# A change to a kernel

A Trainium2 kernel in raw Bass. Each change is traced through the code before it is run; then its result is given, and at the end why.

## The inputs

From the reference program:

~~~python
D_MODEL = 1024
BATCH = 1
SEQ = 512
DEPTH = 2
N_MIXERS = 2
MIX_WIDTH = D_MODEL
X_WIDTH = D_MODEL // 4
N_X_HEADS = 4
X_HEAD_DIM = X_WIDTH // N_X_HEADS
SEQ_MIX_WIDTH = MIX_WIDTH - X_WIDTH
LIN_HEAD_DIM = 128
N_LIN_HEADS = SEQ_MIX_WIDTH // LIN_HEAD_DIM
CONV_WIDTH = 4
CHUNK = 64
SB_HEAD_DIM = 64
N_SB_HEADS = SEQ_MIX_WIDTH // SB_HEAD_DIM
SB_BLOCK = 128
N_MEM = 256
D_FF = 4 * D_MODEL
EPS = 1e-6
N_A_LAYERS = (DEPTH + 1) // 2
N_B_LAYERS = DEPTH // 2
IN_A = 4 * SEQ_MIX_WIDTH + 2 * N_LIN_HEADS + X_WIDTH
IN_B = 3 * SEQ_MIX_WIDTH + X_WIDTH
DEPTH_2 = 1
HG_HEADS = 8
HG_DK = 128
HG_DV = D_MODEL // HG_HEADS
HG_KW = HG_HEADS * HG_DK
HG_VW = HG_HEADS * HG_DV
HG_CHUNK = 32
CONV_WIDTH_2 = D_MODEL
CONV_K = 31
IN_SIZES = (HG_KW, HG_KW, HG_VW, HG_VW, CONV_WIDTH_2, CONV_WIDTH_2, D_MODEL, D_MODEL)
IN_SPLITS = tuple(int(s) for s in np.cumsum(IN_SIZES)[:-1])
N_IN = sum(IN_SIZES)
PEER_HEADS = 8
PEER_NKEYS = 128
PEER_EXPERTS = PEER_NKEYS * PEER_NKEYS
def setup_inputs(seed=0):
    out = dict(first_inputs(seed))
    for name, value in second_inputs(seed + 1).items():
        if name != "x":
            out[name + "_2"] = value
    return out
def setup_inputs(seed=0):
    import zlib
    import numpy as np
    out = dict(_drawn_inputs(seed))
    spreads = {}
    factors = {'mem_norm': 3.521,
     'dt_bias_a': 8.0,
     'ada_b_2': 7.698,
     'norm1_g_2': 8.0,
     'lb_logits_2': 3.765,
     'hg_norm_g_2': 8.0,
     'conv_b_2': 64.0,
     'conv_ln_g_2': 64.0,
     'conv_ln_b_2': 64.0,
     'norm2_g_2': 40.023,
     'final_g_2': 7.812}
    for name, (base, spread) in spreads.items():
        noise = np.random.default_rng([zlib.crc32(name.encode()), seed]).standard_normal(out[name].shape)
        drawn = base * np.exp(spread * noise) if base else spread * noise
        out[name] = jnp.asarray(drawn.astype(out[name].dtype))
    for name, factor in factors.items():
        out[name] = (out[name] * factor).astype(out[name].dtype)
    return out
~~~

## The kernel

This version passes the check below. Parts that the changes do not touch are left out, as marked.

~~~python
from contextlib import ExitStack
import concourse.bass as bass
from concourse import mybir
F32 = mybir.dt.float32
F32R = mybir.dt.float32r
U32 = mybir.dt.uint32
ALU = mybir.AluOpType
ACT = mybir.ActivationFunctionType
AX_X = mybir.AxisListType.X
P = 128
SEQ = 512
D = 1024
DT = D // P
# ... lines 14 to 21 left out
LH = MW // P
# ... lines 23 to 30 left out
HH = 8
# ... lines 32 to 36 left out
RING = 4
# ... lines 38 to 43 left out
class Tile:
    def __init__(self, sem, n, bank, use):
        self.sem, self.n, self.bank, self.use = sem, n, bank, use
# ... lines 47 to 49 left out
        self.slot, self.load, self.before = slot, load, before
        self.then = None
def build(nc, a, out):
    ctx = ExitStack()
    with ctx:
# ... lines 55 to 59 left out
        X = sb("residual", [P, DT, SEQ])
        with nc.sbuf_tensor("split_normed", [P, DT, SEQ], F32R) as split_H:
# ... lines 62 to 65 left out
        with nc.sbuf_tensor("split_arena", [P, ARENA], F32R) as split_arena:
# ... lines 67 to 91 left out
        sqb = sb("squares", [P, 2, SEQ])
        rstd = sb("rstd", [P, 2, SEQ])
        small6 = sb("head_scalars", [LH, 2])
        psum = [ctx.enter_context(nc.psum_tensor(f"bank{i}", [P, 512], F32)) for i in range(8)]
# ... lines 96 to 103 left out
        def region(off, tiles, width=SEQ):
            return arena[:, off:off + tiles * width].rearrange("p (t n) -> p t n", n=width)
        landed = [sem(f"weights_landed{i}") for i in range(RING)]
        half_done = sem("half_unit_done")
        psum_full = sem("psum_full")
        bank_out = [sem(f"bank_read{i}") for i in range(8)]
# ... lines 110 to 119 left out
        def aux(bank):
            count["aux"] += 1
            uses[bank] += 1
            return Tile(psum_full, count["aux"], bank, uses[bank])
# ... lines 124 to 149 left out
        def column_units(w, first, n, ada=False):
            us = []
# ... lines 152 to 159 left out
        norms = [aux(4)]
# ... lines 161 to 176 left out
        def split_units(us):
            for u in us:
                u.split = split_halves[0]
                split_halves[0] += 2
# ... lines 181 to 208 left out
        for g in range(LH // GH):
            d = {"prep": [[aux(4 * (j % 2) + b) for b in range(4)] for j in range(GH)], "X": [], "TX": [], "UX": []}
            for lv in range(LEVELS):
                d["X"].append([aux(2 * j) for j in range(GH)])
# ... lines 213 to 247 left out
        norms.append(aux(4))
# ... lines 249 to 267 left out
        norms.append(aux(4))
# ... lines 269 to 281 left out
        split_units(wide_units)
        ln_mean, ln_var = aux(5), aux(4)
        yb_units, yb_tiles = column_units(a["w_b_2"][0], 0, D // UNIT_N)
        zg_units, zg_tiles = [], []
        hg = []
        for h in range(HH):
            if h % 2 == 0:
                zg_units.append(unit(k_major(w2)[:, :, Z_G + P * h:Z_G + P * (h + 2)]))
            zg_tiles.append(half_tile(zg_units[-1], h % 2, h % 4))
            e = {"diag": aux(6)}
            if h:
                hg[h - 1]["kv"] = aux(6)
            e["lv"] = [aux(4 + lv % 2) for lv in range(LEVELS)]
            if h:
                hg[h - 1]["o"] = aux(7)
            e["kturn"], e["vturn"] = aux(6), aux(7)
            hg.append(e)
        hg[HH - 1]["kv"], hg[HH - 1]["o"] = aux(6), aux(7)
        zga_units, zga_tiles = column_units(w2, Z_GA, D // UNIT_N)
# ... lines 301 to 308 stand in the diff
        for g in range(PH // SG):
            for j in range(SG * g, SG * (g + 1)):
                pq_units.append(unit(wq[:, :, UNIT_N * j:UNIT_N * (j + 1)], slots=2))
                pq_tiles += [half_tile(pq_units[-1], h, (2 * j + h) % 4) for h in range(2)]
            if g == 0:
                tok_turns = [[aux(2 * (n % 2) + i) for i in range(2)] for n in range(TT)]
# ... lines 315 to 323 left out
        norms.append(aux(4))
# ... lines 325 to 350 left out
        def split_region(off, tiles, width=SEQ):
            return split_arena[:, off:off + tiles * width].rearrange("p (t n) -> p t n", n=width)
        mlp_w = [split_arena[:, i * HALVES * 1024:(i + 1) * HALVES * 1024].rearrange("p (s n) -> p s n", n=1024) for i in range(2)]
        M_HID = 2 * HALVES * 1024
        hid_hi, hid_lo = [split_region(M_HID + i * QT * SEQ, QT) for i in range(2)]
        in_hi, in_lo = [split_region(M_HID + (2 * QT + i * DT) * SEQ, DT) for i in range(2)]
# ... lines 357 to 371 left out
        PAD = CONV_B - 1
        glu = arena[:, 0:DT * (SEQ + PAD)].rearrange("p (t n) -> p t n", n=SEQ + PAD)
        yb_f = region(0, DT)
        A2 = DT * (SEQ + PAD)
        hq_f, hk_f, hb_f, hv_f = [region(A2 + i * DT * SEQ, DT) for i in range(4)]
        F2 = A2 + 4 * DT * SEQ
        hs_f = region(F2, 8)
        h_dif, h_pair, h_score = [hs_f[:, 2 * i:2 * i + 2, :] for i in range(3)]
# ... lines 380 to 386 stand in the diff
        pq_f = region(0, HP)
        key_rows = arena[:, F2:F2 + HP * P].rearrange("p (i d) -> p i d", d=P)
        rows = arena[:, HP * SEQ:HP * SEQ + GATHER * D].rearrange("p (s d) -> p s d", d=D)
        keys_t, score_s = ring[:, 2, :], ring[:, 3, :]
        work_a, work_b = [memk[:, i, :, :].rearrange("p t n -> p (t n)") for i in range(2)]
        h_tok = Y[:, :, :].rearrange("p a n -> p (a n)").rearrange("p (t d) -> p t d", d=D)
        y_acc = H[:, :, :].rearrange("p a n -> p (a n)").rearrange("p (t d) -> p t d", d=D)
        tk = sqb[:, :, :].rearrange("p a n -> p (a n)")
# ... lines 395 to 441 left out
        split_ready = sem("weight_split_ready")
        in_high = sem("input_high_ready")
        in_split = sem("input_split_ready")
# ... lines 445 to 447 left out
        mix_ready = sem("mix_ready")
# ... lines 449 to 468 left out
        merged = sem("merged_ready")
# ... lines 470 to 488 left out
        def full(eng, t):
            eng.wait_ge(t.sem, t.n)
        def have(eng, t):
            eng.wait_ge(bank_out[t.bank], t.use)
        def free(pe, t):
            if t.use > 1:
                pe.wait_ge(bank_out[t.bank], t.use - 1)
        pre_mlp = [2, 4]
        class Chain:
            def __init__(self, eng, s):
                self.eng, self.s, self.n = eng, s, 0
# ... lines 500 to 503 left out
            def link(self, ins):
                self.eng.wait_ge(self.s, self.mark(ins))
            def wait(self, n):
                self.eng.wait_ge(self.s, n)
# ... lines 508 to 513 left out
        def f32(ap):
            return ap.bitcast(F32)
        def blk(ap, n):
            return ap[:, n * P:(n + 1) * P]
        def raw(u):
            return ring[:, u.slot, :].rearrange("p (k n) -> p k n", n=UNIT_N)
# ... lines 520 to 539 left out
        def _(sp):
            sp.dma_start(x_rows, a["x"].rearrange("o (t p) d -> p (o t) d", p=P)).then_inc(s_x, 16)
            sp.dma_start(mem_rows, a["mem"].rearrange("o (t p) d -> p (o t) d", p=P)).then_inc(s_mem, 16)
            def load(u):
                if u.before:
                    sp.wait_ge(half_done, 2 * (u.before.u + 1))
                sp.dma_start(ring[:, u.slot, 0:u.src.shape[1] * u.cols].rearrange("p (k n) -> p k n", n=u.cols),
                             u.src).then_inc(landed[u.slot], 16)
            def load_mlp(l):
                up, down = k_major(a["w_up"][l]), k_major(a["w_down"][l])
                with sp.Fori(0, QUARTERS) as i:
                    for j, u in enumerate(mlps[l]["units"]):
                        src = (up[:, :, bass.ds(i * (4 * UNIT_N) + j * UNIT_N, UNIT_N)] if j < 4 else
                               down[:, bass.ds(i * QT, QT), (j - 4) * UNIT_N:(j - 3) * UNIT_N])
                        sp.wait_ge(half_done, i * 16 + 2 * (u.before.u + 1))
                        sp.dma_start(ring[:, u.slot, :].rearrange("p (k n) -> p k n", n=UNIT_N),
                                     src).then_inc(landed[u.slot], 16)
            for u in units[:mlps[0]["first"]]:
                load(u)
            load_mlp(0)
            for u in units[mlps[0]["first"] + 8 * QUARTERS:mlps[1]["first"]]:
                load(u)
# ... lines 562 to 568 stand in the diff
                load(u)
            for n in range(TT):
                have(sp, out_turn[n][0])
                have(sp, out_turn[n][1])
                sp.dma_start(out[0, n * P:(n + 1) * P, :], h_tok[:, n, :]).then_inc(stored, 16)
            sp.wait_ge(stored, 16 * TT)
        @block.gpsimd
        def _(pool):
# ... lines 577 to 581 left out
            def select(t, pattern, op, base, cm, fill):
                return pool.affine_select(out=t, in_=t, pattern=pattern, compare_op=op, fill=fill, base=base,
# ... lines 584 to 595 left out
            ch.link(pool.iota(iota_i[:], [[1, TOPK]], base=0, channel_multiplier=0))
            pool.tensor_copy(iota16[:], iota_i[:]).then_inc(s_const, 1)
            def scale_modulation(layer):
                for u in ada_units:
                    if u.layer == layer:
                        pool.wait_ge(landed[u.slot], 16 * u.load)
# ... lines 602 to 604 left out
            for g, d in enumerate(delta):
                for lv in range(LEVELS):
                    for j in range(GH):
                        if lv == 0:
                            have(pool, d["prep"][j][3])
                        else:
                            full(pool, d["X"][lv - 1][j])
# ... lines 612 to 615 left out
            def split_half(u, h, w, waits, at):
                part = raw(u)[:, :, h * P:(h + 1) * P]
                hi, lo = [x[:, (u.split + h) % w[0].shape[1], :].rearrange("p (k n) -> p k n", n=P) for x in w]
                for s_, v in waits:
                    pool.wait_ge(s_, v)
                pool.tensor_tensor(hi, part, bc_mid(ones[:], DT), ALU.mult).then_inc(split_hi, 1)
                pool.wait_ge(split_hi, at)
                pool.tensor_tensor(lo, part, f32(hi), ALU.subtract).then_inc(split_ready, 1)
            for l in range(DEPTH):
                if l:
                    scale_modulation(l)
                with pool.Fori(0, QUARTERS) as i:
                    for u in mlps[l]["units"]:
                        for h in range(2):
                            split_half(u, h, mlp_w, ((landed[u.slot], i * 32 + 16 * u.load),
                                                     (half_done, i * 16 + 2 * u.u + h + 1 - HALVES)),
                                       i * 16 + u.split + h + 1)
            for u in wide_units:
                for h in range(2):
                    split_half(u, h, wide_w, ((landed[u.slot], 16 * u.load), (half_done, 2 * u.u + h - 1)), u.split + h + 1)
            pool.wait_ge(cum_ready, 1)
            for h in range(HH):
                for lv in range(LEVELS):
# ... lines 639 to 643 left out
                        pool.wait_ge(h_pairs, r - 1 if lv >= 2 else h * LEVELS)
                    mid = b[:, :, half - 1:half].to_broadcast([P, SEQ // (2 * half), half])
                    pool.tensor_tensor(dif[:, :, 0:half], mid, b[:, :, 0:half], ALU.subtract)
                    pool.tensor_tensor(dif[:, :, half:], b[:, :, half:], mid, ALU.subtract).then_inc(h_sub, 1)
                if h:
# ... lines 649 to 654 stand in the diff
                for table in (a["peer_u_2"][0], a["peer_v_2"][0]):
                    if phase % 2 == 0 and n:
                        pool.wait_ge(odd_free, PH + n * NE // 2)
                    with pool.Fori(0, PH // 2) as i:
                        pool.wait_ge(pass_done, i * 9 + (phase * 36 + 1))
                        pool.wait_ge(id_ready, i + (n * (PH // 2) + 1))
                        pool.tensor_tensor(gate_pass[:], zeros[:, 0:1], zeros[:, 0:1], ALU.add).then_inc(pass_done, 1)
                        for half in range(2):
# ... lines 663 to 665 left out
                            for k in range(TOPK):
                                if k % 4 == 0:
# ... lines 668 to 673 left out
                                    pool.tensor_tensor(gate_pass[:], zeros[:, 0:1], zeros[:, 0:1], ALU.add).then_inc(
# ... lines 675 to 680 left out
        def _(pe):
            nrm = [0]
            def norm_sum(t, width=SEQ, sq=None):
                i = nrm[0]
                nrm[0] += 1
                free(pe, t)
                for k in range(DT):
                    pe.wait_ge(sq_ready, DT * i + k + 1)
                    m = pe.matmul(psum[t.bank][:, 0:width], ones[:], sq[:, k, :] if sq is not None else
                                  sqb[:, k % 2, 0:width], start=k == 0, stop=k == DT - 1)
                    if k < DT - 1:
                        m.then_inc(sq_used, 1)
                    else:
                        m.then_inc(psum_full, 1)
            def block_of(u, k, c, n=P):
                return ring[:, u.slot, k * u.cols + c:k * u.cols + c + n]
            def project(us, tiles, rhs, width=SEQ, ready=None):
                for j, u in enumerate(us):
                    pe.wait_ge(landed[u.slot], 16 * u.load)
                    for h in range(2):
                        t = tiles[2 * j + h]
                        free(pe, t)
                        for k in range(DT):
                            if ready and j == 0 and h == 0:
                                ready(k)
                            m = pe.matmul(psum[t.bank][:, 0:width], block_of(u, k, h * P), rhs[:, k, :],
                                          start=k == 0, stop=k == DT - 1)
                        m.then_inc(half_done, 1)
                    modulation(u.then)
            def modulation(u):
# ... lines 711 to 714 left out
                if c == 0:
                    free(pe, t)
                pe.wait_ge(mod_sum, u.ada + 1)
                for h in range(2):
                    pe.matmul(psum[t.bank][:, c + h:c + h + 1], mod_part[:, u.ada % 2, h * P:(h + 1) * P], ones[:, 0:1],
                              start=True, stop=True).then_inc(half_done, 1)
# ... lines 721 to 723 left out
            def turn(t, parts):
                free(pe, t)
# ... lines 726 to 731 left out
            def cross_attention(l):
                c = cross[l]
                q, kk, vv = memq_of[l], memk[:, l], memv[:, l]
                def scores(x):
                    r = slice((x % 2) * XD, (x % 2) * XD + XD)
                    for b in range(2):
                        t = c["sc"][x][b]
                        free(pe, t)
# ... lines 740 to 761 left out
            def head_sums(tiles, base):
                for i, t in enumerate(tiles):
                    free(pe, t)
                    pe.wait_ge(hs_ready, base + i + 1)
                    pe.matmul(psum[t.bank][:], ones[:], sqb[:, i % 2, :], start=True, stop=True).then_inc(psum_full, 1)
            def split_product(u, h, w, t, a_hi, a_lo, ready):
                hi, lo = [x[:, (u.split + h) % w[0].shape[1], :].rearrange("p (k n) -> p k n", n=P) for x in w]
                for k in range(DT):
                    ready(k)
                    pe.matmul(psum[t.bank][:], hi[:, k, :], a_hi[:, k, :], start=k == 0, stop=False)
                    pe.matmul(psum[t.bank][:], lo[:, k, :], a_hi[:, k, :], start=False, stop=False)
                    m = pe.matmul(psum[t.bank][:], hi[:, k, :], a_lo[:, k, :], start=False, stop=k == DT - 1)
                m.then_inc(half_done, 1)
            def mlp(l):
                m = mlps[l]
                with pe.Fori(0, QUARTERS) as i:
                    for j, u in enumerate(m["units"]):
                        up = j < 4
                        a_hi, a_lo = (in_hi, in_lo) if up else (hid_hi, hid_lo)
                        for h in range(2):
                            t = (m["up_tiles"] if up else m["down_tiles"])[2 * (j % 4) + h]
                            pe.wait_ge(split_ready, i * 16 + u.split + h + 1)
                            pe.wait_ge(bank_out[t.bank], i * 4 + (t.use - 1))
                            def ready(k):
                                if j == 0 and h == 0:
                                    pe.wait_ge(in_split, DT * l + k + 1)
# ... lines 788 to 804 left out
            for l in range(DEPTH):
                uk, uv = kv_units[l]
                project([uk], key_tiles[l], mem_n, NMEM, normed if l == 0 else None)
                pe.wait_ge(landed[uv.slot], 16 * uv.load)
                for n in range(2):
# ... lines 810 to 814 left out
                    m.then_inc(half_done, 1)
# ... lines 816 to 819 left out
            pe.wait_ge(landed[head_unit.slot], 16 * head_unit.load)
            for h, t in enumerate(head_tiles):
# ... lines 822 to 825 left out
                m.then_inc(half_done, 1)
# ... lines 827 to 927 left out
            def mixed(l):
                def ready(k):
                    if k < MT:
                        if l == 0:
                            pe.wait_ge(mix_ready, k + 1)
# ... lines 933 to 938 left out
                return ready
            project(out_units[0], out_tiles[0], H, ready=mixed(0))
            norm_sum(post[0], sq=branch_sq)
            norm_sum(mlps[0]["norm"])
            mlp(0)
            norm_sum(norms[2])
            project(sq_units, sq_tiles, H, ready=normed)
            for j, u in enumerate(sv_units):
                pe.wait_ge(landed[u.slot], 16 * u.load)
                for h in range(2):
                    t = sv_tiles[2 * j + h]
                    free(pe, t)
# ... lines 951 to 954 left out
                    m.then_inc(half_done, 1)
                modulation(u.then)
            project(memq_units[1], memq_tiles[1], H)
            pre[0] += 1
            cross_attention(1)
            def stick_scores(h):
                r = slice((h % 2) * SD, (h % 2) * SD + SD)
                for j, t in enumerate(stick[h]["z"]):
                    free(pe, t)
# ... lines 964 to 968 left out
            for h in range(SH):
# ... lines 970 to 972 left out
                for j, t in enumerate(stick[h]["sum"]):
                    pe.wait_ge(soft_ready, TT * (h + 1))
                    free(pe, t)
# ... lines 976 to 980 left out
                free(pe, t)
# ... lines 982 to 987 left out
            project(out_units[1], out_tiles[1], H, ready=mixed(1))
            norm_sum(post[1], sq=branch_sq)
            norm_sum(mlps[1]["norm"])
            mlp(1)
            norm_sum(norms[3])
            for j, (u, h) in enumerate((u, h) for u in wide_units for h in range(2)):
                t = (glu_tiles + zf_tiles + zq_tiles + zi_tiles + zgb_tiles)[j]
                pe.wait_ge(split_ready, u.split + h + 1)
                free(pe, t)
                split_product(u, h, wide_w, t, split_H, wide_lo,
                              lambda k: pe.wait_ge(in_split, DEPTH * DT + k + 1) if j == 0 else None)
            free(pe, ln_mean)
# ... lines 1000 to 1003 left out
            norm_sum(ln_var)
            project(yb_units, yb_tiles, Y, ready=lambda k: pe.wait_ge(ln_out, k + 1))
            def hgrn_kv(h):
                t = hg[h]["kv"]
                free(pe, t)
                have(pe, hg[h]["kturn"])
                have(pe, hg[h]["vturn"])
# ... lines 1011 to 1013 left out
            def hgrn_out(h):
                t = hg[h]["o"]
                free(pe, t)
                pe.wait_ge(h_qd, h + 1)
                have(pe, hg[h]["kv"])
                have(pe, hg[h]["lv"][LEVELS - 1])
                for n in range(TT):
                    if n:
                        pe.matmul(blk(psum[t.bank], n), blk(h_state, n - 1), blk(hq_f[:, h, :], n), start=True, stop=False)
                    m = pe.matmul(blk(psum[t.bank], n), blk(hv_f[:, h, :], n), blk(h_score[:, h % 2, :], n), start=n == 0,
                                  stop=True)
                m.then_inc(psum_full, 1)
            for t in zq_tiles + zi_tiles:
                have(pe, t)
# ... lines 1028 to 1039 stand in the diff
                    m = pe.matmul(blk(psum[t.bank], n), blk(hk_f[:, h, :], n), blk(hq_f[:, h, :], n), start=True, stop=True)
                m.then_inc(psum_full, 1)
# ... lines 1042 to 1047 stand in the diff
                    for n in range(TT):
# ... lines 1049 to 1054 stand in the diff
                turn(hg[h]["kturn"], [blk(h_kdec, n) for n in range(TT)])
                turn(hg[h]["vturn"], [blk(hv_f[:, h, :], n) for n in range(TT)])
            hgrn_kv(HH - 1)
            hgrn_out(HH - 1)
# ... lines 1059 to 1070 stand in the diff
                for x in pq_tiles[4 * i:4 * i + 4]:
                    have(pe, x)
                for j in range(4):
                    m = pe.matmul(blk(psum[t.bank], j), blk(pq_f[:, 4 * i + j, :], n), blk(keys_t, 4 * i + j), start=True,
                                  stop=True)
                m.then_inc(psum_full, 1)
            for t in key_turn:
                have(pe, t)
            for g in range(PH // SG):
                project(pq_units[SG * g:SG * (g + 1)], pq_tiles[2 * SG * g:2 * SG * (g + 1)], H, ready=normed if g == 0 else None)
# ... lines 1081 to 1089 left out
            for n in range(TT):
                for t in row_sums[n]:
                    free(pe, t)
# ... lines 1093 to 1111 left out
            norm_sum(norms[5])
# ... lines 1113 to 1119 left out
        def _(act):
# ... lines 1121 to 1128 left out
            def norm_scale(t, src, ready, width=SEQ, scale=1.0 / D, sq=None):
                i = nrm[0]
                nrm[0] += 1
                for k in range(DT):
                    ready(act, k)
                    if k >= 2 and sq is None:
                        act.wait_ge(sq_used, (DT - 1) * i + k - 1)
                    act.activation(sqb[:, k % 2, 0:width] if sq is None else sq[:, k, :], src[:, k, :],
                                   ACT.Square).then_inc(sq_ready, 1)
                full(act, t)
                act.activation(rstd[:, 0, 0:width], psum[t.bank][:, 0:width], ACT.Ln, bias=eps[:, 0:1],
                               scale=scale).then_inc(bank_out[t.bank], 1)
                have(act, t)
                act.activation(rstd[:, 0, 0:width], rstd[:, 0, 0:width], ACT.Exp, scale=-0.5).then_inc(rstd_ready, 1)
            def head_scale(tiles, base, src, scale, ready=None, tail=None):
                def finish(i):
                    t = tiles[i]
                    full(act, t)
                    if i >= 2:
                        act.wait_ge(hn_out, base + i - 1)
# ... lines 1149 to 1152 left out
                for i in range(len(tiles)):
                    if ready:
                        ready(i)
                    act.activation(sqb[:, i % 2, :], src[:, i, :], ACT.Square).then_inc(hs_ready, 1)
                    if i:
                        finish(i - 1)
                finish(len(tiles) - 1)
            def take(t, dst, func=ACT.Copy, width=SEQ, rows=slice(0, P)):
# ... lines 1161 to 1175 left out
            def branch_out(tiles, t):
                def ready(eng, k):
# ... lines 1178 to 1180 left out
            def mlp(l):
                m = mlps[l]
                for k in range(DT):
                    act.wait_ge(norm_out, DT * pre_mlp[l] + k + 1)
                    act.activation(in_hi[:, k, :], H[:, k, :], ACT.Copy).then_inc(in_high, 1)
                with act.Fori(0, QUARTERS) as i:
                    for j, t in enumerate(m["up_tiles"]):
                        act.wait_ge(up_ready, i * QT + (FT * l + j + 1))
                        act.wait_ge(t.sem, i * 16 + t.n)
                        act.activation(sqb[:, j % 2, :], psum[t.bank][:], ACT.Relu).then_inc(bank_out[t.bank], 1)
                        act.wait_ge(bank_out[t.bank], i * 4 + t.use)
                        act.activation(sqb[:, j % 2, :], sqb[:, j % 2, :], ACT.Square).then_inc(relu_ready, 1)
                def added(eng, k):
                    t = m["down_tiles"][k]
                    eng.wait_ge(bank_out[t.bank], t.use + 4 * (QUARTERS - 1))
                norm_scale(m["post"], Y, added, sq=branch_sq)
            upd = [0]
            def residual(eng, k):
                eng.wait_ge(x_ready, DT * (upd[0] - 1) + k + 1)
# ... lines 1200 to 1257 left out
            for n, st in enumerate(scan):
                for g in range(2):
                    t = st["o"][g]
                    full(act, t)
                    act.activation(q_f[:, g * GH:(g + 1) * GH, n * P:(n + 1) * P], psum[t.bank][:, 0:GH * P].rearrange(
                        "p (h c) -> p h c", c=P), ACT.Copy).then_inc(bank_out[t.bank], 1)
# ... lines 1264 to 1270 left out
            for i, t in enumerate(sq_tiles):
                full(act, t)
                dst, s = (sq_f[:, i, :], SD ** -0.5) if i < MT else (sk_f[:, i - MT, :], 1.0)
                act.activation(dst, psum[t.bank][:], ACT.Copy, scale=s).then_inc(bank_out[t.bank], 1)
            for i, t in enumerate(sv_tiles):
                full(act, t)
                j, h = divmod(i, 2)
                act.activation(sv_tok[:, 2 * h:2 * h + 2, j * UNIT_N:(j + 1) * UNIT_N],
                               psum[t.bank][:].rearrange("p (t w) -> p t w", w=UNIT_N), ACT.Copy).then_inc(bank_out[t.bank], 1)
# ... lines 1280 to 1311 left out
            norm_scale(mlps[1]["norm"], X, residual)
# ... lines 1313 to 1317 left out
            norm_scale(norms[3], X, residual)
            for k in range(DT):
                act.wait_ge(norm_out, DT * (DEPTH * 2 + 1) + k + 1)
                act.activation(split_H[:, k, :], sqb[:, k % 2, :], ACT.Copy).then_inc(in_high, 1)
            for j in range(DT // 2):
                for h in range(2):
# ... lines 1324 to 1327 left out
                    act.activation(sqb[:, h, :], psum[t.bank][:], ACT.Sigmoid).then_inc(bank_out[t.bank], 1)
            for k, t in enumerate(zf_tiles):
                take(t, hb_f[:, k, :], ACT.Sigmoid)
            for k, t in enumerate(zq_tiles):
                take(t, hq_f[:, k, :])
# ... lines 1333 to 1335 left out
            for k, t in enumerate(zgb_tiles):
                take(t, yb_f[:, k, :], ACT.Sigmoid)
            full(act, ln_mean)
            act.activation(rstd[:, 1, :], psum[ln_mean.bank][:], ACT.Copy, scale=1.0 / D).then_inc(bank_out[ln_mean.bank], 1)
            log_exp_table()
            norm_scale(ln_var, Y, lambda eng, k: eng.wait_ge(centered, k + 1))
# ... lines 1342 to 1351 left out
            for h in range(HH):
                e = hg[h]
# ... lines 1354 to 1356 left out
                if h:
                    take(hg[h - 1]["o"], hq_f[:, h - 1, :])
                act.wait_ge(h_sub, (h + 1) * (LEVELS + 1))
                act.activation(h_kdec, h_kdec, ACT.Exp)
                if h:
                    have(act, hg[h - 1]["kv"])
                act.activation(h_eb, hb_f[:, h, :], ACT.Exp).then_inc(h_tail, 1)
                if h:
                    full(act, hg[h - 1]["kv"])
                take(e["kturn"], h_kdt)
                take(e["vturn"], hv_f[:, h, :])
                take(zg_tiles[h], Y[:, h, :])
            take(hg[HH - 1]["o"], hq_f[:, HH - 1, :])
            for t in zg_tiles:
                have(act, t)
            act.activation(Y[:, :, :], Y[:, :, :], ACT.Silu).then_inc(gate2_ready, 1)
            for k, t in enumerate(zga_tiles):
# ... lines 1374 to 1382 stand in the diff
                if g == 0:
                    for n in range(TT):
                        for i in range(2):
                            take(tok_turns[n][i], h_tok[:, n, 512 * i:512 * (i + 1)])
                take(peer_scores[0][g], score_s[:, 512 * g:512 * (g + 1)])
            for n in range(TT + 1):
# ... lines 1389 to 1401 left out
            norm_scale(norms[5], X, lambda eng, k: eng.wait_ge(x_ready, 4 * DT + 1))
# ... lines 1403 to 1405 left out
        def _(dve):
# ... lines 1407 to 1418 left out
            def add_branch(gain):
# ... lines 1420 to 1422 left out
                for k in range(DT + 1):
# ... lines 1424 to 1426 left out
                    if k:
                        ch.wait(marks[k - 1])
                        dve.tensor_tensor(X[:, k - 1, :], X[:, k - 1, :], Y[:, k - 1, :], ALU.add).then_inc(x_ready, 1)
            def sum_modulation(u):
                dve.wait_ge(mod_scaled, u.ada + 1)
                if u.ada >= 2:
                    dve.wait_ge(half_done, 2 * (ada_units[u.ada - 2].u + 1))
                dve.tensor_reduce(mod_part[:, u.ada % 2, :], raw(u).rearrange("p k n -> p n k"), AX_X,
                                  ALU.add).then_inc(mod_sum, 1)
            def keep_modulation(layer):
                t = ada_tiles[layer]
                full(dve, t)
                dve.tensor_tensor(ada[:].rearrange("p a k -> p (a k)")[:, t.first:t.end], psum[t.bank][:, 0:t.end - t.first],
                                  vec[:, voff["ada_b_2"] + t.first:voff["ada_b_2"] + t.end], ALU.add).then_inc(
                    bank_out[t.bank], 1)
            def mlp(l):
                m = mlps[l]
                for k in range(DT):
                    dve.wait_ge(in_high, DT * l + k + 1)
                    dve.tensor_tensor(in_lo[:, k, :], H[:, k, :], f32(in_hi[:, k, :]), ALU.subtract).then_inc(in_split, 1)
# ... lines 1447 to 1449 left out
                with dve.Fori(0, QUARTERS) as i:
                    for j in range(QT):
                        dve.wait_ge(relu_ready, i * QT + (FT * l + j + 1))
                        dve.tensor_copy(hid_hi[:, j, :], sqb[:, j % 2, :]).then_inc(hid_high, 1)
                        dve.wait_ge(hid_high, i * QT + (FT * l + j + 1))
                        dve.tensor_tensor(hid_lo[:, j, :], sqb[:, j % 2, :], f32(hid_hi[:, j, :]),
                                          ALU.subtract).then_inc(up_ready, 1)
                    for k, t in enumerate(m["down_tiles"]):
                        dve.wait_ge(t.sem, i * 16 + t.n)
                        dve.tensor_tensor(Y[:, k, :], Y[:, k, :], psum[t.bank][:], ALU.add).then_inc(bank_out[t.bank], 1)
# ... lines 1460 to 1538 left out
            for g, d in enumerate(delta):
                heads = range(g * GH, (g + 1) * GH)
                for j, h in enumerate(heads):
# ... lines 1542 to 1549 left out
                    dve.tensor_tensor(kdec_tok[:, h, :], psum[gb.bank][:, P - 1::P], gc_tok[:, :, h],
                                      ALU.subtract).then_inc(bank_out[gb.bank], 1)
# ... lines 1552 to 1563 left out
                for j in range(GH):
                    dve.wait_ge(lvl_ready, (g * LEVELS) * GH + j + 1)
                    dve.tensor_tensor(chunks(U_t[j]), eye, chunks(B_t[j]), ALU.subtract).then_inc(unit_ready, 1)
                    t = d["X"][0][j]
                    full(dve, t)
                    dve.tensor_tensor(chunks(T_t[j]), eye, chunks(psum[t.bank]), ALU.subtract).then_inc(bank_out[t.bank], 1)
                for lv in range(1, LEVELS):
                    for j in range(GH):
                        if lv < LEVELS - 1:
                            t = d["TX"][lv][j]
                            full(dve, d["UX"][lv][j])
                            dve.tensor_tensor(T_t[j], T_t[j], psum[t.bank][:], ALU.subtract).then_inc(bank_out[t.bank], 1)
                        t = d["UX"][lv][j]
                        full(dve, t)
                        dve.tensor_tensor(U_t[j], U_t[j], psum[t.bank][:], ALU.subtract).then_inc(bank_out[t.bank], 1)
# ... lines 1579 to 1590 left out
            for n, st in enumerate(scan):
                for g in range(2):
                    if n:
# ... lines 1594 to 1596 left out
                        dve.tensor_tensor(v, v, psum[t.bank][:, 0:GH * P].rearrange("p (h e) -> p h e", e=P),
                                          ALU.subtract).then_inc(bank_out[t.bank], 1)
# ... lines 1599 to 1610 left out
            for h in range(LH):
# ... lines 1612 to 1615 left out
                dve.tensor_tensor(H[:, h, :], q_f[:, h, :], gate_f[:, h, :], ALU.mult).then_inc(mix_ready, 1)
# ... lines 1617 to 1626 left out
            def softplus(h):
                for j, t in enumerate(stick[h]["z"]):
# ... lines 1629 to 1632 left out
                    dve.scalar_tensor_tensor(dst, psum[t.bank][:, j * P:], 0.0, stick_tmp[:, j, j * P:], ALU.max,
                                             ALU.add).then_inc(bank_out[t.bank], 1)
# ... lines 1635 to 1655 left out
            dve.tensor_tensor(lb[:, 0, :], vec[:, l0:l0 + DT], lb[:, 0, :], ALU.subtract).then_inc(lb_exp, 1)
# ... lines 1657 to 1660 left out
            def modulate(i):
# ... lines 1662 to 1664 left out
                for k in range(DT + 1):
# ... lines 1666 to 1668 left out
                    if k:
                        ch.wait(marks[k - 1])
                        dve.tensor_scalar(H[:, k - 1, :], H[:, k - 1, :], ada[:, 3 * i, k - 1:k], None,
                                          ALU.add).then_inc(norm_out, 1)
            nrm[0] += 1
            dve.wait_ge(rstd_ready, nrm[0])
            for k in range(DT + 1):
                if k < DT:
                    if k >= 2:
                        dve.wait_ge(in_split, DEPTH * DT + k - 1)
                    m = ch.mark(dve.scalar_tensor_tensor(sqb[:, k % 2, :], X[:, k, :], mod_gain[:, 0, k:k + 1], rstd[:, 0, :],
                                                         ALU.mult, ALU.mult))
                if k:
                    dve.wait_ge(in_high, DEPTH * DT + k)
                    dve.tensor_tensor(wide_lo[:, k - 1, :], sqb[:, (k - 1) % 2, :], f32(split_H[:, k - 1, :]),
                                      ALU.subtract).then_inc(in_split, 1)
                if k < DT:
                    ch.wait(m)
                    dve.tensor_scalar(sqb[:, k % 2, :], sqb[:, k % 2, :], ada[:, 0, k:k + 1], None, ALU.add).then_inc(norm_out, 1)
# ... lines 1688 to 1693 left out
            for j in range(DT // 2):
                for h in range(2):
# ... lines 1696 to 1698 left out
                    dve.tensor_tensor(glu[:, 2 * j + h, PAD:], psum[t.bank][:], sqb[:, h, :], ALU.mult).then_inc(
                        bank_out[t.bank], 1)
            for k in range(0, DT, 2):
                for kk in (k, k + 1):
                    have(dve, glu_tiles[4 * (kk // 2) + kk % 2])
                m2 = [ch.mark(dve.tensor_scalar(Y[:, kk, :], glu[:, kk, 0:SEQ], vcol("conv_w_2", kk), vcol("conv_b_2", kk),
                                                ALU.mult, ALU.add)) for kk in (k, k + 1)]
                for j in range(1, CONV_B):
                    for s_, kk in enumerate((k, k + 1)):
                        ch.wait(m2[s_])
                        m = dve.scalar_tensor_tensor(Y[:, kk, :], glu[:, kk, j:j + SEQ], vcol("conv_w_2", j * DT + kk),
                                                     Y[:, kk, :], ALU.mult, ALU.add)
# ... lines 1711 to 1715 left out
            for k in range(DT):
                dve.tensor_tensor(H[:, k, :], f32(split_H[:, k, :]), f32(wide_lo[:, k, :]), ALU.add).then_inc(in_joined, 1)
            dve.wait_ge(in_joined, DT)
            fm = []
            for k, t in enumerate(zf_tiles):
                have(dve, t)
                dve.tensor_scalar(hb_f[:, k, :], hb_f[:, k, :], lb[:, 1, k:k + 1], lb[:, 0, k:k + 1], ALU.mult,
                                  ALU.add).then_inc(forget_ready, 1)
            for k in range(DT):
                dve.wait_ge(forget_ready, k + 1)
                fm.append(ch.mark(dve.tensor_scalar(hk_f[:, k, :], hb_f[:, k, :], -1.0, 1.0, ALU.mult, ALU.add)))
            have(dve, ln_mean)
            for k in range(DT):
                dve.tensor_tensor(Y[:, k, :], Y[:, k, :], rstd[:, 1, :], ALU.subtract).then_inc(centered, 1)
# ... lines 1730 to 1737 left out
            for lv in range(LEVELS + 1):
# ... lines 1739 to 1743 left out
                ch.link(dve.tensor_tensor(dst[:, :, h:], src[:, :, h:], src[:, :, 0:P - h], ALU.add))
                src, dst = dst, src
            dve.wait_ge(cum_ready, 1)
            for k, t in enumerate(yb_tiles):
                full(dve, t)
                have(dve, zgb_tiles[k])
                dve.tensor_tensor(yb_f[:, k, :], psum[t.bank][:], yb_f[:, k, :], ALU.mult).then_inc(bank_out[t.bank], 1)
            def chunk_states(h):
                t = hg[h]["kv"]
                full(dve, t)
                if h:
                    full(dve, hg[h - 1]["o"])
                ch.link(dve.tensor_copy(blk(h_state, 0), blk(psum[t.bank], 0)))
                for n in range(1, TT - 1):
                    m = dve.scalar_tensor_tensor(blk(h_state, n), blk(h_state, n - 1), h_eb[:, n * P + P - 1:n * P + P],
                                                 blk(psum[t.bank], n), ALU.mult, ALU.add)
# ... lines 1760 to 1763 left out
            for h in range(HH):
                e = hg[h]
# ... lines 1766 to 1768 left out
                if h >= 2:
                    full(dve, hg[h - 2]["o"])
                dve.tensor_tensor(chunks(score), chunks(psum[t.bank]), bc_mid(ident[:], TT), ALU.mult).then_inc(
                    bank_out[t.bank], 1)
                def pairs(lv):
# ... lines 1774 to 1777 left out
                    elif h:
                        full(dve, hg[h - 1]["lv"][LEVELS - 2 + lv])
                    dve.wait_ge(h_exp, r + 1)
                    v = [x.rearrange("p (n w) -> p n w", w=2 * half) for x in
                         (h_pair[:, lv % 2, :], h_dif[:, lv % 2, :], hk_f[:, h, :], hq_f[:, h, :])]
# ... lines 1783 to 1791 left out
                    full(dve, tl)
                    have(dve, e["lv"][lv - 1] if lv else e["diag"])
                    dve.copy_predicated(chunks(score), bc_mid(level_mask[:, lv, :].bitcast(U32), TT),
                                        chunks(psum[tl.bank])).then_inc(bank_out[tl.bank], 1)
                dve.wait_ge(h_tail, h + 1)
                dve.tensor_tensor(h_kdec, h_kdec, hk_f[:, h, :], ALU.mult).then_inc(h_kd, 1)
                dve.tensor_tensor(hq_f[:, h, :], hq_f[:, h, :], h_eb, ALU.mult).then_inc(h_qd, 1)
            chunk_states(HH - 1)
            dve.wait_ge(gate2_ready, 1)
            for h in range(HH):
                dve.wait_ge(hr_ready, 3 * LH + h + 1)
                dve.scalar_tensor_tensor(hq_f[:, h, :], hq_f[:, h, :], vcol("hg_norm_g_2", h), rstd[:, h % 2, :], ALU.mult,
# ... lines 1804 to 1815 stand in the diff
                                         ALU.add).then_inc(bank_out[t.bank], 1)
            modulate(1)
            s3 = score_s.rearrange("p (i c) -> p i c", c=P)
            left_keys = work_a.rearrange("p (i c) -> p i c", c=P)
            left_sums = work_a.rearrange("p (h c) -> p h c", c=TOPK * TOPK)
            sums = work_b
            def best16(groups, val, idx, src, left):
                for lo in (0, 8):
                    cur = src if lo == 0 else left
                    for i in range(groups):
                        ch.mark(dve.max(val[:, i, lo:lo + 8], cur[:, i, :]))
                    m = ch.n
                    for i in range(groups):
                        ch.wait(m - groups + 1 + i)
                        ch.mark(dve.max_index(idx[:, i, lo:lo + 8], val[:, i, lo:lo + 8], cur[:, i, :]))
                        if lo == 0:
                            ch.mark(dve.match_replace(left[:, i, :], val[:, i, lo:lo + 8], cur[:, i, :], -3.0e38))
                    ch.wait(ch.n)
            def search(n, g):
# ... lines 1835 to 1842 left out
                ch.link(dve.tensor_tensor(sums.rearrange("p (h x y) -> p h x y", x=TOPK, y=TOPK),
                                          pair[:, :, 0, :].unsqueeze(3).to_broadcast(grid),
                                          pair[:, :, 1, :].unsqueeze(2).to_broadcast(grid), ALU.add))
# ... lines 1846 to 1850 left out
                for side, dst in ((0, e_first), (1, e_second)):
# ... lines 1852 to 1856 left out
                    ch.link(dve.tensor_reduce(dst[:, es], hit, AX_X, ALU.add))
                ch.link(dve.scalar_tensor_tensor(e_first[:, es], e_first[:, es], float(NKEY), e_second[:, es], ALU.mult,
                                                 ALU.add))
                dve.tensor_copy(experts[n % 2][:, es], e_first[:, es]).then_inc(id_ready, 1)
                dve.tensor_tensor(gates[n % 2][:, es].rearrange("p (h k) -> p h k", k=TOPK), best[:, heads, :],
                                  best[:, heads, 0:1].to_broadcast([P, SG, TOPK]), ALU.subtract).then_inc(soft_in, 1)
# ... lines 1863 to 1867 left out
            def row_dots(n, first, count):
                phase = 2 * n
                with dve.Fori(0, count) as i:
                    dve.wait_ge(dots_taken, i + (n * PH + first + 1))
                    for k in range(TOPK):
                        dve.wait_ge(row_landed[k], i * 16 + 16 * (phase * PH + first + 1))
                        dve.tensor_tensor_reduce(rows[:, k, :], rows[:, k, :], h_tok[:, n, :], 1.0, 0.0, ALU.mult, ALU.add,
# ... lines 1875 to 1879 left out
            for n in range(TT):
# ... lines 1881 to 1892 left out
                ch.link(dve.tensor_reduce(gate_sum[:, 0, :], g3, AX_X, ALU.add))
# ... lines 1894 to 1902 left out
                for g in range(PH // SG):
                    with dve.Fori(0, SG) as i:
# ... lines 1905 to 1913 left out
                        for k in range(0, TOPK, 2):
                            dve.wait_ge(row_free, i * TOPK + (at + k - 2))
                            dve.wait_ge(row_landed[k], i * 16 + 16 * (phase * PH + g * SG + 1))
                            part = y_acc[:, k // 2 % 2, :]
                            dve.scalar_tensor_tensor(part, rows[:, k, :], row_w[:, k:k + 1], part, ALU.mult, ALU.add).then_inc(
# ... lines 1919 to 1956 left out
~~~

## The check

Each version is built for the chip and then run in the instruction-level simulator with its race detector on. The run must end, and the outputs must be finite and agree with the reference within bounds. A version can fail by a data race, a semaphore race, a deadlock, NaN or inf, wrong values, a read of memory that it has not written, or a refusal by the build. The simulator fills memory that was never written with NaN and refuses most reads of bytes that still belong to an earlier tile. The race detector takes semaphore waits and drains, with what follows from them, as order. Queue order serves between TensorE's matmuls and transposes, except in the row-tile case below; on another engine it does not order a compute instruction's write after an earlier compute instruction's read, whatever the distance. It also counts as data races, when nothing orders them, two engines on one PSUM bank and 32-partition quadrant, reads included; two matmuls from different row tiles of one tiling mode into one bank and quadrant; and two Pool instructions in which different Q7 cores both read or both write the same 16 partitions, the cores being counted from each operand's start partition. A wait on an engine's compute instruction covers its earlier compute instructions. Most reads of SBUF or PSUM bytes last written under another tensor's name are refused, padding included.

## Change 1, to the kernel above

~~~diff
--- before.py
+++ after.py
@@ -301,8 +301,9 @@
         hg_sums = [aux(4 + h % 4) for h in range(HH)]
         ya_units, ya_tiles = column_units(a["w_a_2"][0], 0, D // UNIT_N)
         wo_units, wo_tiles = column_units(a["w_out_2"][0], 0, D // UNIT_N)
+        split_units(ya_units + wo_units)
+        norms.append(aux(4))
         key_turn = [aux(4 + i) for i in range(HP // 4)]
-        norms.append(aux(4))
         SG = 2
         pq_units, pq_tiles, tok_turns, peer_scores = [], [], [], [[]]
         wq = k_major(a["peer_wq_2"][0])
@@ -380,7 +381,8 @@
         h_kdec, h_eb = hs_f[:, 6, :], hs_f[:, 7, :]
         h_kdt, h_state = rstd[:, 0, :], rstd[:, 1, :]
         zga_f = hb_f
-        merged_f = hk_f
+        mixed_lo = split_region(A2 + 3 * DT * SEQ, DT)
+        merged_hi, merged_lo = split_region(A2, DT), split_region(A2 + DT * SEQ, DT)
         wide_lo = split_region(A2 + DT * SEQ, DT)
         wide_w = [split_arena[:, F2 + i * 2048:F2 + (i + 1) * 2048].rearrange("p (s n) -> p s n", n=1024) for i in range(2)]
         mod_gain = sb("modulated_gain", [P, 2, DT])
@@ -562,7 +564,7 @@
             load_mlp(1)
             for u in units[mlps[1]["first"] + 8 * QUARTERS:pq_units[0].u]:
                 load(u)
-            for t in ya_tiles:
+            for t in wo_tiles:
                 have(sp, t)
             sp.dma_start(key_rows, a["peer_keys_2"].rearrange("o h s n d -> n (o h s) d")).then_inc(s_keys, 16)
             for u in pq_units:
@@ -649,6 +651,12 @@
                     full(pool, hg[h - 1]["kturn"])
                 pool.tensor_tensor(chunks(h_kdec), chunks(hb_f[:, h, :])[:, :, P - 1:P].to_broadcast([P, TT, P]),
                                    chunks(hb_f[:, h, :]), ALU.subtract).then_inc(h_sub, 1)
+            for i, u in enumerate(ya_units + wo_units):
+                for h in range(2):
+                    t = hg[HH - 1]["o"]
+                    split_half(u, h, wide_w, ((landed[u.slot], 16 * u.load),
+                                              (bank_out[t.bank], t.use) if i == 0 else (half_done, 2 * u.u + h - 1)),
+                               u.split + h + 1)
             pool.memset(gate_pass[:], 0.0).then_inc(pass_done, 1)
             phase = 0
             for n in range(TT):
@@ -1028,12 +1036,14 @@
             pe.wait_ge(in_joined, DT)
             pe.wait_ge(cum_ready, 1)
             for h in range(HH):
-                u, t = zg_units[h // 2], zg_tiles[h]
-                pe.wait_ge(landed[u.slot], 16 * u.load)
-                free(pe, t)
-                for k in range(DT):
+                def gate(k):
+                    u, t = zg_units[h // 2], zg_tiles[h]
+                    if k == 0:
+                        pe.wait_ge(landed[u.slot], 16 * u.load)
+                        free(pe, t)
                     m = pe.matmul(psum[t.bank][:], block_of(u, k, (h % 2) * P), H[:, k, :], start=k == 0, stop=k == DT - 1)
-                m.then_inc(half_done, 1)
+                    if k == DT - 1:
+                        m.then_inc(half_done, 1)
                 t = hg[h]["diag"]
                 free(pe, t)
                 for n in range(TT):
@@ -1042,6 +1052,7 @@
                 if h:
                     hgrn_kv(h - 1)
                 for lv in range(LEVELS):
+                    gate(lv)
                     t = hg[h]["lv"][lv]
                     free(pe, t)
                     pe.wait_ge(h_pairs, h * LEVELS + lv + 1)
@@ -1049,6 +1060,7 @@
                         p = blk(h_pair[:, lv % 2, :], n)
                         m = pe.matmul(blk(psum[t.bank], n), p, p, start=True, stop=True)
                     m.then_inc(psum_full, 1)
+                gate(DT - 1)
                 if h:
                     hgrn_out(h - 1)
                 pe.wait_ge(h_kd, h + 1)
@@ -1059,12 +1071,17 @@
             project(zga_units, zga_tiles, H)
             pre[0] += 1
             head_sums(hg_sums, 3 * LH)
-            project(ya_units, ya_tiles, hq_f, ready=lambda k: pe.wait_ge(mix_ready, LH + k + 1))
-            project(wo_units, wo_tiles, merged_f, ready=lambda k: pe.wait_ge(merged, k + 1))
+            for us, tiles, hi, lo, base in ((ya_units, ya_tiles, split_H, mixed_lo, 3 * DT),
+                                            (wo_units, wo_tiles, merged_hi, merged_lo, 4 * DT)):
+                for j, t in enumerate(tiles):
+                    u, h = us[j // 2], j % 2
+                    pe.wait_ge(split_ready, u.split + h + 1)
+                    free(pe, t)
+                    split_product(u, h, wide_w, t, hi, lo, lambda k: pe.wait_ge(in_split, base + k + 1) if j == 0 else None)
+            norm_sum(norms[4])
             pe.wait_ge(s_keys, 16)
             for i, t in enumerate(key_turn):
                 turn(t, [key_rows[:, 4 * i + j, :] for j in range(4)])
-            norm_sum(norms[4])
             def key_scores(n, i):
                 t = peer_scores[n][i]
                 free(pe, t)
@@ -1374,9 +1391,15 @@
                 take(t, zga_f[:, k, :], ACT.Sigmoid)
             log_exp_table()
             head_scale(hg_sums, 3 * LH, hq_f, 1.0 / P, lambda i: have(act, hg[i]["o"]))
+            for h in range(HH):
+                act.wait_ge(mix_ready, LH + h + 1)
+                act.activation(split_H[:, h, :], hq_f[:, h, :], ACT.Copy).then_inc(in_high, 1)
+            for k in range(DT):
+                act.wait_ge(merged, k + 1)
+                act.activation(merged_hi[:, k, :], sqb[:, k % 2, :], ACT.Copy).then_inc(in_high, 1)
+            norm_scale(norms[4], X, lambda eng, k: have(eng, wo_tiles[k]))
             for i, t in enumerate(key_turn):
                 take(t, keys_t[:, 512 * i:512 * (i + 1)])
-            norm_scale(norms[4], X, lambda eng, k: have(eng, wo_tiles[k]))
             for g in range(PH // SG):
                 for i in range(2 * SG * g, 2 * SG * (g + 1)):
                     take(pq_tiles[i], pq_f[:, i, :])
@@ -1804,12 +1827,25 @@
                                          ALU.mult).then_inc(hn_out, 1)
                 dve.wait_ge(hn_out, 3 * LH + h + 1)
                 dve.tensor_tensor(hq_f[:, h, :], hq_f[:, h, :], Y[:, h, :], ALU.mult).then_inc(mix_ready, 1)
+            for h in range(HH):
+                dve.wait_ge(in_high, 3 * DT + h + 1)
+                dve.tensor_tensor(mixed_lo[:, h, :], hq_f[:, h, :], f32(split_H[:, h, :]), ALU.subtract).then_inc(in_split, 1)
+            def merged_rest(k):
+                dve.wait_ge(in_high, 4 * DT + k + 1)
+                dve.tensor_tensor(merged_lo[:, k, :], sqb[:, k % 2, :], f32(merged_hi[:, k, :]), ALU.subtract).then_inc(
+                    in_split, 1)
             for k, t in enumerate(ya_tiles):
                 full(dve, t)
                 have(dve, zga_tiles[k])
-                dve.tensor_tensor(merged_f[:, k, :], psum[t.bank][:], zga_f[:, k, :], ALU.mult).then_inc(bank_out[t.bank], 1)
+                if k >= 2:
+                    dve.wait_ge(in_split, 4 * DT + k - 1)
+                part = sqb[:, k % 2, :]
+                dve.tensor_tensor(part, psum[t.bank][:], zga_f[:, k, :], ALU.mult).then_inc(bank_out[t.bank], 1)
                 have(dve, t)
-                dve.tensor_tensor(merged_f[:, k, :], merged_f[:, k, :], yb_f[:, k, :], ALU.add).then_inc(merged, 1)
+                dve.tensor_tensor(part, part, yb_f[:, k, :], ALU.add).then_inc(merged, 1)
+                if k:
+                    merged_rest(k - 1)
+            merged_rest(DT - 1)
             for k, t in enumerate(wo_tiles):
                 full(dve, t)
                 dve.scalar_tensor_tensor(X[:, k, :], psum[t.bank][:], ada[:, 2, k:k + 1], X[:, k, :], ALU.mult,
~~~

### Trace

1. Hunks in order.
- Builder: `split_units(ya_units + wo_units)`; `norms.append(aux(4))` now precedes `key_turn`.
- Buffers: `merged_f` goes. `mixed_lo`, `merged_hi` and `merged_lo` arrive in `split_arena`.
- SP: keys wait for `wo_tiles` instead of `ya_tiles`.
- Pool: splits ya/wo weights into `wide_w`, before the gather phase.
- PE: zg matmuls are spread by `gate(k)`. ya/wo become `split_product`, and `norm_sum(norms[4])` precedes the key turns.
- ACT: writes `split_H` and `merged_hi`; `norm_scale(norms[4])` precedes the key takes.
- DVE: writes `mixed_lo`, forms merged in `sqb`, writes `merged_lo`.

2. Regions, in columns. A2 = 8·542 = 4336. hq_f is 4336..8432, hk_f ..12528, hb_f ..16624, hv_f ..20720 = F2, and hs_f is F2..F2+4096. So `merged_hi` lies on hq_f, `merged_lo` on hk_f, `mixed_lo` on hv_f, and `wide_w` on hs_f. `zga_f` (hb_f) and `yb_f` (0..4096) stay apart. All end within ranges already used.

3. Does `gate` cover k = 0..7? It runs for lv in range(LEVELS), then `gate(DT - 1)`. The value of LEVELS is in left-out lines. The printed intra-chunk score is a diagonal under `ident` plus one mask per level over chunks of P = 128, with blocks of `2 * half`. Halves 1..64 make seven levels, and fewer would leave the passing kernel's scores incomplete. So LEVELS = 7, giving k = 0..6 and then 7. `for lv in range(LEVELS + 1)` in the cumulative sum would be eight passes, where shifts 1..64 need seven. Lines 1739 to 1743 are left out, so what the extra pass does is not shown; the score decomposition still fixes seven.

4. Is the open zg group disturbed? It sits in bank h%4. The loop's other groups use banks 6, 4, 5 and 7. `first_mm` clears bits only in its own bank, as the Trainium skill's PSUM page states, so the zg sum survives. `u, t` are local to `gate`, so the outer `t` is untouched, and `h` is that of the current trip.

5. Can the spread matmuls deadlock? `gate(0)` needs the weights landed and bank h%4 read. For h = 4 the previous use is zg 0, taken by ACT in trip 0. `hgrn_out(h-1)` follows `gate(7)`, which waits on nothing new. ACT's `take(zg_tiles[h])` comes after the turns, which PE issues after `gate(7)`. half_done still rises in unit order, because the other groups in the loop count on psum_full. No cycle.

6. Pool's first split write lands on hs_f. The wait is bank_out[7] >= the use of hg[7]["o"]. ACT raises it after `hgrn_out(7)`, which waited h_qd 8 (DVE's read of h_eb), have kv (chunk_states) and the last level (h_score). Earlier PE work read h_pair and h_kdec, and h_pairs and h_exp cover h_dif. Every reader is ordered before the write. For i = 0, h = 1 the same wait serves the other slot, which has not yet been used for ya. Next, for unit u and h = 0, half_done >= 2u-1 means half 2u-2, the former user of slot 0, is done. h = 1 gives 2u, so half 2u-1 is done. The units ya and wo are consecutive.

7. Split counts: `split_units` assigns wide, then ya, then wo, and Pool runs in that order. Pool waits `split_hi` at `u.split + h + 1` before reading hi back. PE waits the same number on split_ready. All operands start at partition 0, so each Q7 core keeps to its own 16 partitions.

8. SP's ring reuse waits half_done of the old unit. That matmul waited split_ready, so Pool's ring read is covered. `keys_t` (ring 2) is written after a key turn that PE issues after all wo products. key_rows (F2..F2+2048, named arena) is loaded after have(wo_tiles), when PE and Pool are finished with wide_w.

9. in_high totals 24 before this stage (8+8+8), and in_split is also 24. Mixed takes 25..32 and merged 33..40. The waits `3 * DT + h + 1`, `4 * DT + k + 1` and base 3·DT/4·DT give exactly these.

10. Does ACT overwrite H while PE reads it, if split_H shares H's bytes (allocation left out)? ACT took every zga tile first, waiting on PE's completions. Those follow the zg and zga reads of H. Later `modulate(1)` writes H after full(wo_tiles), which follows PE's ya reads of split_H. Either placement is safe.

11. merged_hi[k] over hq_f: ACT itself read hq_f for split_H, and queue order alone would not order that write. DVE waited in_high 32 before its last mixed subtraction, and `merged` >= k+1 follows it, so both ACT's and DVE's reads are ordered. mixed_lo over hv_f: DVE writes after head sums of o(7), which follow PE's last hv_f read. merged_lo over hk_f: that data was last used in the hg loop, and likewise ordered.

12. sqb in the ya loop. k = 0: full(ya 0) follows `head_sums` on PE, so sqb is free. k = 2: in_split >= 33 means merged_rest(0) is finished, and it had waited in_high 33, ACT's read of slot 0. k = 7: in_split >= 38 is merged_rest(5), issued in trip 6. It is reachable. The add waits have(t) for its own first write. merged_rest(7) is issued after the loop and needs ACT's copy of k = 7, which waits merged 8. PE needs DVE only to free banks. No loop forms.

13. norm_scale(norms[4]) writes sqb after have(wo_tiles[0]). That DVE increment follows both last merged_rest reads. bank 4 is then norm first, key_turn[0] second, in builder, PE and ACT alike. psum_full counts agree. pq_f over merged_hi is written after pq matmuls, behind the wo products.

14. Legality and names: hi/lo pairs are written and read under split names, or through `f32` bitcasts of them. The F32R outputs from Pool, ACT and DVE repeat forms the wide stage used. No printed line reads merged_f afterwards.

15. Weighing: the riskiest new access is Pool's write of `wide_w` over h_score/h_eb, closed by `(bank_out[t.bank], t.use) if i == 0`. Next is merged_hi over hq_f, closed by the in_high/merged chain. What remains is the unprinted LEVELS, which the level decomposition fixes at 7. The three-product split should keep values close. The forecast is a pass.

Verdict before the run: it passes the check (chance of passing: 87 in 100).

### Result

The version passed the check.

## Why change 1 passed

A near version deadlocked:

~~~text
DeadlockException: Deadlock detected!
simulate(): machine quiescent with 26 timeline(s) still parked — deadlock:
  core 0 I-12051: parked on SemWait { wait: SyncWait { sync_type: semaphore, id: 132, ant_name: Some("head_norm_ready"), wait_mode: sem_ge_imm, wait_value: Some(21), wait_reg: None }, receive_overhead_ns: 8 }
  core 0 I-1407: parked on SemWait { wait: SyncWait { sync_type: semaphore, id: 104, ant_name: Some("half_unit_done"), wait_mode: sem_ge_imm, wait_value: Some(321), wait_reg: None }, receive_overhead_ns: 35 }
[cut]
~~~

From that version to this one:

~~~diff
--- before.py
+++ after.py
@@ -1822,7 +1822,4 @@
             chunk_states(HH - 1)
             dve.wait_ge(gate2_ready, 1)
-            def mixed_rest(h):
-                dve.wait_ge(in_high, 3 * DT + h + 1)
-                dve.tensor_tensor(mixed_lo[:, h, :], hq_f[:, h, :], f32(split_H[:, h, :]), ALU.subtract).then_inc(in_split, 1)
             for h in range(HH):
                 dve.wait_ge(hr_ready, 3 * LH + h + 1)
@@ -1831,7 +1828,7 @@
                 dve.wait_ge(hn_out, 3 * LH + h + 1)
                 dve.tensor_tensor(hq_f[:, h, :], hq_f[:, h, :], Y[:, h, :], ALU.mult).then_inc(mix_ready, 1)
-                if h:
-                    mixed_rest(h - 1)
-            mixed_rest(HH - 1)
+            for h in range(HH):
+                dve.wait_ge(in_high, 3 * DT + h + 1)
+                dve.tensor_tensor(mixed_lo[:, h, :], hq_f[:, h, :], f32(split_H[:, h, :]), ALU.subtract).then_inc(in_split, 1)
             def merged_rest(k):
                 dve.wait_ge(in_high, 4 * DT + k + 1)
~~~

The tightest place is the handshake between ACT's `head_scale` and DVE's loop over heads. In `finish(i)`, ACT waits `hn_out` for `base + i - 1` when `i >= 2`, with base 3·6 = 18. ACT raises `in_high` past 24 only in the loop after `head_scale` has finished all eight heads. The last such wait, in `finish(7)`, is for 24, so DVE must raise `hn_out` to 24, in trips 0 to 5, without waiting on that `in_high`. The separate `for h in range(HH):` with `dve.wait_ge(in_high, 3 * DT + h + 1)`, placed after the head loop, keeps this right.

The near version called `mixed_rest(h - 1)` inside the head loop. In trip 1, DVE had raised `hn_out` to 20, then waited for `in_high` 25. ACT passed `finish(2)` (19) and `finish(3)` (20) and stopped in `finish(4)` at 21. The printed `head_norm_ready` wait of 21 fits this. DVE's own wait for 21 on `hr_ready` belongs to trip 2, which it never reached. `half_unit_done` 321 is likely Pool's `2 * u.u + h - 1` with h = 0 and u = 161, a split behind the stalled PE.

The deciding rule comes from the code: a wait needs an increment that is not itself behind that wait. The interleaved `merged_rest(k - 1)` is safe because ACT's merged loop waits only on `merged`, raised in trip k-1.

On a chip. No chip run of this version is shown, and a pass in the simulator leaves that open.

The trace in hindsight. The forecast was right, but no step traced the cycle the near version hit: step 9 only counted `in_high`, and step 11 only ordered memory. The buffer, bank and count checks of steps 6 to 13 support the pass.

Step 12 is false in "PE needs DVE only to free banks": PE also waits `in_split`, 25 to 32 for ya and 33 to 40 for wo, which DVE raises. No cycle follows, since DVE's merged loop needs only ya tiles from PE.

Step 3 inferred LEVELS, whose value is in left-out lines. The pass settles it at 7: with 6, `gate` would skip k = 6. What the extra cumulative pass does stays unprinted. Step 10 left open whether `split_H` shares bytes with `H`, and covered both cases.

To carry over. When a per-item step that waits on another engine moves into or out of a loop, check whether that engine raises the semaphore only after a loop that itself waits on this one, and run both loops with their semaphore values until one stops or both end: here ACT stopped only in its fifth `finish`.
